# A change to a kernel

A Trainium2 kernel in raw Bass. Each change is traced through the code before it is run; then its result is given, and at the end why.

## The inputs

From the reference program:

~~~python
D_MODEL = 1024
BATCH = 1
SEQ = 128
DEPTH = 4
DEC_BATCH = 1
DEC_SEQ = 128
PAST_LEN = 128
GRID_W = 64
MIXER_KINDS = ('attn', 'mlstm', 'gla')
N_MIXERS = 3
EPS = 1e-6
ATT_HEADS = 16
ATT_KV_HEADS = 4
ATT_GROUP = ATT_HEADS // ATT_KV_HEADS
HEAD_DIM = D_MODEL // ATT_HEADS
WINDOW = 128
Q_BLOCK = 128
ROPE_BASE = 10000.0
MLSTM_HEADS = 8
MLSTM_DK = D_MODEL // MLSTM_HEADS
MLSTM_DV = 2 * D_MODEL // MLSTM_HEADS
MLSTM_CHUNK = 64
CONV_W = 3
GLA_HEADS = 4
GLA_DK = D_MODEL // 2 // GLA_HEADS
GLA_DV = D_MODEL // GLA_HEADS
GLA_GATE_RANK = 16
GLA_TAU = 16.0
GLA_CHUNK = 16
N_EXPERTS = 16
N_GROUPS = 4
EXPERTS_PER_GROUP = N_EXPERTS // N_GROUPS
TOP_K = 2
D_EXPERT = D_MODEL // 2
kernel_name = 'hybrid_dit_attn_mlstm_gla_moe_step'
~~~

## The kernel

This version passes the check below. Parts that the changes do not touch are left out, as marked.

~~~python
from contextlib import ExitStack
import numpy as np
import concourse.bass as bass
from concourse import mybir
F32 = mybir.dt.float32
I32 = mybir.dt.int32
ALU = mybir.AluOpType
ACT = mybir.ActivationFunctionType
AX = mybir.AxisListType
P = 128
D = 1024
T = 128
N2 = 2 * T
KD = D // P
DEPTH = 4
EPS = 1e-6
HEADS, KV, HD = 16, 4, 64
MH, MDK, MDV = 8, 128, 256
GH, GDK, GDV = 4, 128, 256
# ... lines 20 to 25 stand in the diff
NB = T // GB
CONST = {}
def constants():
    cols, at = [], 0
    def add(name, a):
        nonlocal at
        full = np.zeros((P, a.shape[1]), np.float32)
        full[:a.shape[0]] = a
        CONST[name] = (at, at + a.shape[1])
        cols.append(full)
        at += a.shape[1]
    i = np.arange(P)
    add("ident", np.eye(P))
    add("ones", np.ones((P, P)))
# ... lines 40 to 42 left out
    pos = np.where(f[:, None] < half, (i // 64)[None, :], (i % 64)[None, :]).astype(np.float32)
    ang = pos * inv.astype(np.float32)[f % nf][:, None]
# ... lines 45 to 72 left out
    add("code_e", np.broadcast_to(np.tile(np.arange(16.0), 3), (P, 48)))
# ... lines 74 to 78 left out
PR = {"n1": 0, "n2": 32, "fin": 64, "cc": 72, "cl": 80, "mg": 88, "gg": 104, "ba": 112,
      "bm": 128, "conv": 320, "n0": 368}
NPR = 384
def plan_chunks():
    chunks = []
    mod = lambda l, lo, hi: [("mod", l, c) for c in range(lo, hi)]
    chunks += mod(0, 0, 4)
    chunks += [("qkv", 0, 2)] + mod(0, 4, 8) + [("qkv", 0, 0)] + mod(0, 8, 12) + [("qkv", 0, 1)] + mod(1, 0, 8)
    chunks += [("wo", 0, 0), ("wo", 0, 1)]
    for l in range(DEPTH):
        if l == 1:
            for c in range(12):
                chunks += [("min", 1, c)] + (mod(2, c, c + 1) if c < 8 else [])
            chunks += [("c0", 1, 0)] + [("mout", 1, (c, r)) for c in range(2) for r in range(2)]
        if l == 2:
            for c in range(6):
                chunks += [("gin", 2, c)] + (mod(3, 2 * c, 2 * c + 2) if c < 4 else [])
            chunks += [("s0", 2, 0)] + [("gout", 2, c) for c in range(2)]
        if l == 3:
# ... lines 98 to 104 stand in the diff
def mod_count(l, c):
    return 14 * l + c + 1 + (c > 3) + (c > 9)
WARM = (8, 2, 8, 4, 8, 1)
UNITS = [(0, c) for c in range(4, 12)] + [(1, c) for c in range(4)]
# ... lines 109 to 115 left out
STEP = {name: (sem, i + 1) for sem, names in STEPS.items() for i, name in enumerate(names)}
def program(nc, I, O):
    with ExitStack() as ctx:
        def sb(name, shape, dt=F32):
            return ctx.enter_context(nc.sbuf_tensor(name, shape, dt))
        sems = {}
        def S(name):
            name = STEP[name][0] if name in STEP else name
            if name not in sems:
                sems[name] = ctx.enter_context(nc.semaphore(name))
            return sems[name]
        PS = ctx.enter_context(nc.psum_tensor("PS", [P, 8, 512], F32))
        ring = sb("ring", [P, RING, 8, 512])
        CN = sb("consts", [P, NCONST])
        PRM = sb("prm", [P, NPR])
        X = sb("X", [P, KD, N2])
        H = sb("H", [P, KD, N2])
        SQ = sb("SQ", [P, KD, N2])
        RS = sb("RS", [P, 2, N2])
        MC = sb("MC", [P, 2, 96])
        CS = sb("CS", [P, KD, 32])
        RW = sb("RW", [P, KD, NE])
        RB = sb("RB", [P, NE])
        SK = sb("SK", [P, 2, HEADS])
# ... lines 140 to 146 stand in the diff
        def shaped(v, shape):
            if len(shape) == 2:
                return v.rearrange("p (a b) -> p a b", a=shape[0])
            if len(shape) == 3:
# ... lines 151 to 154 left out
        def ar(at, *shape):
            n = int(np.prod(shape))
            assert at + n <= ARN, (at, shape)
            return shaped(arena[:, at:at + n], shape)
        def sq(at, *shape):
            return shaped(SQ[:, :, :].rearrange("p a b -> p (a b)")[:, at:at + int(np.prod(shape))], shape)
        def sm(at, *shape):
            return shaped(small[:, at:at + int(np.prod(shape))], shape)
        def c_(name):
            a, b = CONST[name]
            return CN[:, a:b]
        def prm(name, n, off=0):
            return PRM[:, PR[name] + off:PR[name] + off + n]
        def bank(b, lo=0, hi=512):
            return PS[:, b, lo:hi]
        def mod_col(l, v, k, s):
            j = (v * 8 + k) * 2 + s
            return MC[:, l % 2, j:j + 1]
        def last(ap, n):
            return ap.unsqueeze(len(ap.shape)).broadcast_to(list(ap.shape) + [n])
        def mid(ap, n):
# ... lines 176 to 195 stand in the diff
        KDUP = ar(2560, KV, 3, T)
        KC = ar(4096, 512)
        VL = ar(4608, 256)
        CV = ar(4864, 256)
# ... lines 200 to 213 left out
        mRAW = sq(0, 4, N2)
        mROW = sq(1024, 4, N2)
        mSC, mEM = sm(0, N2), sm(256, N2)
        mAC = sm(512, 2, 40)
        mQS = H[:, :, :].rearrange("p a b -> p (a b)").rearrange("p (d h t) -> p d h t", d=2, h=MH)
# ... lines 219 to 240 left out
        def serial(eng):
            count = {}
            def run(ins, sem):
                sem = STEP[sem][0] if sem in STEP else sem
                ins.then_inc(S(sem), 1)
                count[sem] = count.get(sem, 0) + 1
                eng.wait_ge(S(sem), count[sem])
            return run
        def wait(eng, sem, v):
            if not isinstance(v, int) or v > 0:
                eng.wait_ge(S(sem), v)
        def after(eng, name):
            eng.wait_ge(S(name), STEP[name][1])
        def landed(pe, n, i=0):
            pe.wait_ge(S(f"landed{n % RING}"), 16 * (n // RING + 1) + 16 * i)
            return slot_view(CHUNKS[n][0], n % RING)
        def slot_view(kind, slot):
            v = ring[:, slot].rearrange("p a b -> p (a b)")
            if kind in ("wd", ):
                return v.rearrange("p (k n) -> p k n", k=4)
            if kind == "c0":
                return v.rearrange("p (k n) -> p k n", k=32)
            if kind == "s0":
                return v[:, 0:2048].rearrange("p (k n) -> p k n", k=8)
            return ring[:, slot]
        def used(n):
            kind, l, c = CHUNKS[n]
            a = l // 3
            return {"mod": lambda: ("mod_rows", 12 * l + c + 1),
                    "qkv": lambda: ("a_kv", 2 * a + 2) if c == 2 else ("a_q", 8 * a + 4 * c + 4),
                    "wo": lambda: ("a_y", 8 * a + 4 * c + 4),
                    "min": lambda: [("l_qk", 4 * c + 4), ("l_v", 2 * c - 6), ("l_o", 4 * c - 28)][c // 4],
                    "c0": lambda: ("l_h", MH),
                    "mout": lambda: ("l_y", 4 * c[0] + 4) if c[1] else ("l_y0", c[0] + 1),
# ... lines 275 to 283 stand in the diff
            if kind == "mod":
                return cols(I["w_mod"][l], c)
            if kind == "qkv":
                return cols(I[f"attn{l}_w_qkv"], c)
            if kind == "wo":
                return cols(I[f"attn{l}_w_o"], c)
            if kind == "min":
                return cols(I["mlstm1_w_in"], c)
            if kind == "mout":
                return cols(I["mlstm1_w_out"], c[0], c[1])
            if kind == "gin":
                return cols(I["gla2_w_in"], c)
            if kind == "gout":
                return cols(I["gla2_w_out"], c)
            if kind == "c0":
                return I["state_mlstm_C_1"][0].rearrange("d h (j p) k -> p (d h j) k", p=P)
            if kind == "s0":
                return I["state_gla_S_2"][0].rearrange("d h k v -> k (d h) v")
            return expert_weights(kind, l, c)
        def expert_weights(kind, l, e):
            return I["moe_" + kind][l, bass.ds(e, 1)].rearrange("o (p k) n -> p (o k) n", p=P)
# ... lines 305 to 310 left out
        def _(sp):
            def load(n):
                kind, l, c = CHUNKS[n]
                if n == 1:
                    sp.wait_ge(S("load_p"), 16 * 12)
                    sp.wait_ge(S("load_x"), 32)
                if n >= RING:
                    wait(sp, *used(n - RING))
                sp.dma_start(slot_view(kind, n % RING), src_of(kind, l, c)).then_inc(S(f"landed{n % RING}"), 16)
            n = 0
            for l in range(DEPTH):
                while n < POS["wg", l, 0]:
# ... lines 323 to 326 left out
                sp.wait_ge(S("x"), KD * (2 * l + 2))
                sp.wait_ge(S("out"), (32, 80, 112, 144)[l])
                def weight(j, p, par, i):
                    kind = CHUNKS[n + j][0]
                    sem, count = used(n + j)
                    step = 2
                    slot = (n + j) % RING
                    if j < 2:
                        sp.wait_ge(S(f"landed{slot}"), 16 * ((n + j) // RING + par) + 32 * i)
                        dst = EXTRA[j] if par else slot_view(kind, slot)
# ... lines 337 to 343 stand in the diff
                    for par in range(2):
                        for j in range(6):
                            weight(j, 2 * i + par, par, i)
                n += 3 * NE
                sp.wait_ge(S("table"), l + 1)
                nx = sp.value_load(EXI[0:1, 16:17], min_val=0, max_val=8)
                before = sp.value_load(EXI[0:1, 17:18], min_val=1, max_val=64)
                with sp.If(nx > 0):
                    for j in range(3):
                        wait(sp, *used(n - 6 + 2 * j))
                    with sp.Fori(0, nx) as i:
                        e = sp.value_load(EXI[0:1, bass.ds(i, 1)], min_val=0, max_val=NE - 1)
                        sp.wait_ge(S("x_down"), before + i)
                        for j, w in enumerate(("wg", "wu", "wd")):
                            sp.dma_start(slot_view(w, (n - 6 + 2 * j) % RING), expert_weights(w, l, e)).then_inc(S(f"x_landed{j}"), 16)
                sp.wait_ge(S("x_down"), before + nx)
            sp.wait_ge(S("y_sb"), 4)
            sp.dma_start(O["y_prompt"][0], XR[:, 0]).then_inc(S("out"), 16)
            sp.dma_start(O["y_sample"][0], XR[:, 1]).then_inc(S("out"), 16)
            sp.wait_ge(S("out"), 16 * (4 + 3 + 2 + 2))
            for j in range(2):
                sp.wait_ge(S(f"out_C{j}"), 16 * MH)
        @block.gpsimd
        def _(pool):
# ... lines 368 to 371 left out
            for d in range(2):
                for g in range(2):
                    at = 16 * d + 8 * g
                    pool.dma_start(WGT[:, :, g, 32 * d:32 * d + 8], gates[:, :, at:at + 8]).then_inc(S("load_g"), 16)
                    pool.dma_start(BGT[32 * d:32 * d + 8, g:g + 1],
# ... lines 377 to 382 stand in the diff
            for d in range(2):
                for h in range(MH):
                    r = 8 * d + h
                    pool.tensor_copy(mN0[:, r, 32 * d + h:32 * d + h + 1], prm("n0", 1, r)).then_inc(S("n0"), 1)
            pool.wait_ge(S("x"), KD * 4)
            pool.memset(WA1, 0.0).then_inc(S("pad"), 1)
# ... lines 389 to 398 stand in the diff
            A = nc.scalar.activation
            def load(dst, src, sem):
                act.dma_start(dst, src).then_inc(S(sem), 16)
            load(CN[:, :], I["consts"], "load_c")
# ... lines 403 to 417 left out
            for a, l in enumerate((0, 3)):
# ... lines 419 to 557 left out
            def gla():
                after(act, "g_u")
                run(A(gU, PS[0:64, 4, 0:N2], ACT.Copy), "g_u_sb")
                def qk(m):
                    act.wait_ge(S("g_qk"), m + 1)
                    dst = (gQ if m < 4 else gK)[:, 2 * (m % 4):2 * (m % 4) + 2]
# ... lines 564 to 580 left out
                for i in range(2 * NB):
                    d, blk, lo, hi = gla_block(i)
# ... lines 583 to 592 left out
                for h in range(GH):
                    act.wait_ge(S("g_o"), h + 1)
                    v = bank(h).rearrange("p (j n) -> p j n", j=2)
                    run(A(gOG[:, 2 * h:2 * h + 2], v, ACT.Copy), "g_os")
# ... lines 597 to 600 left out
                run(A(mROW[0:8, 1], PS[0:8, 6, 0:N2], ACT.Sqrt, bias=c_("eps")[0:8], scale=1.0 / GDV), "g_root")
                for i in range(4):
                    act.wait_ge(S("g_s"), i + 1)
                    run(A(gSO[:, 2 * i:2 * i + 2], bank(i).rearrange("p (a b) -> p a b", a=2), ACT.Copy), "g_s_sb")
                for d in range(2):
                    load(O["S"][0, d].rearrange("h k v -> k h v"), gSO[:, 4 * d:4 * d + 4], "out")
            def moe(l):
                act.wait_ge(S("logitT"), l + 1)
                run(A(RT[0:NE, 0:N2], PS[0:NE, 5, 0:N2], ACT.Copy), "logitT_sb")
                run(A(RT[0:1, 480:481], eps1, ACT.Sigmoid), "scalar")
                act.wait_ge(S("logit"), l + 1)
                run(A(RT[:, 256:288], bank(4, 0, 32), ACT.Sigmoid), "score")
                for b in range(4):
                    if l + 1 < DEPTH and b < 3:
                        mod(l + 1, 9 + b)
# ... lines 616 to 645 stand in the diff
                with act.If(nx > 0):
                    with act.Fori(0, nx) as i:
                        act.wait_ge(S("x_up"), before + i)
                        evac(SG[0:64], PS[0:64, 4], ACT.Silu, "x_silu", before + i)
                        act.wait_ge(S("x_down"), before + i + 1)
                        evac(YS[0:64, 0:512], PS[0:64, 4], ACT.Copy, "x_part", before + i)
                        evac(YS[0:64, 512:1024], PS[0:64, 5], ACT.Copy, "x_ys", before + i)
            for c in range(4):
                mod(0, c)
            for l in range(DEPTH):
# ... lines 656 to 663 left out
                moe(l)
            norm(2 * DEPTH)
            for k in range(KD):
                act.wait_ge(S("xn"), KD * 2 * DEPTH + k + 1)
                run(A(H[:, k], H[:, k], ACT.Copy, scale=prm("fin", 1, k)), "h0")
# ... lines 669 to 673 left out
        def _(pe):
            mm, tp = pe.matmul, pe.transpose
            def group(out, pairs, sem=None, first=True, final=True, fill=None):
# ... lines 677 to 681 left out
                if sem:
                    ins.then_inc(S(sem), 1)
# ... lines 684 to 689 left out
            pe.nop().then_inc(S("x_down"), 1)
            pe.nop().then_inc(S("x_scatter"), 1)
# ... lines 692 to 702 left out
            def mod_rows(l, c):
                w = landed(pe, POS["mod", l, c])
                if l or c:
                    before = (l, c - 1) if c else (l - 1, 11)
                    pe.wait_ge(S("mod"), mod_count(*before))
# ... lines 708 to 711 left out
            def mod_cols(l, c):
                pe.wait_ge(S("mod_sb"), 12 * l + c + 1)
                rows = MPW if l and c >= 8 else MP[l]
# ... lines 715 to 717 left out
            def sumsq(n):
                pe.wait_ge(S("mod"), mod_count(0, 3) if n == 0 else mod_count((n + 1) // 2, 7) if n % 2 and n < 7 else mod_count(min(n // 2, 3), 11))
                for k in range(KD):
                    pe.wait_ge(S("sq"), KD * n + k + 1)
# ... lines 722 to 815 left out
            def out_proj(sem, base, n0, src, r):
                for c in range(2):
                    w = landed(pe, n0 + c)
                    for m in range(4 * c, 4 * c + 4):
                        if m >= 4:
                            pe.wait_ge(S("x"), KD * (r + 1) + m - 3)
                        group(bank(m % 4, 0, N2), zip(tile(w, m % 4), [src[:, k] for k in range(KD)]), sem)
            def mlstm():
# ... lines 824 to 877 left out
                pe.wait_ge(S("n0"), 16)
# ... lines 879 to 899 left out
                for h in range(MH):
                    wait(pe, "l_c_sb", h - 1)
                    for j in range(2):
                        at = MDV * h + P * j
# ... lines 904 to 911 left out
                tp(PS[0:16, 4, 128:256], mNS, ident).then_inc(S("l_nT"), 1)
# ... lines 913 to 919 left out
                for h in range(MH):
                    wait(pe, "l_hq", h - 3)
                    for j in range(2):
                        at = MDV * h + P * j
# ... lines 924 to 953 left out
            def gla():
# ... lines 955 to 984 left out
                for i in range(2 * NB):
# ... lines 986 to 989 left out
                    d, blk, lo, hi = gla_block(i)
# ... lines 991 to 1011 left out
                for h in range(GH):
                    for j in range(2):
                        at = GDV * h + P * j
# ... lines 1015 to 1044 left out
            def moe(l):
                n0 = POS["wg", l, 0]
# ... lines 1047 to 1049 left out
                for k in range(KD):
                    h_ready(n, k)
                    ins = mm(PS[0:NE, 5, 0:N2], RW[:, k], H[:, k], start=(k == 0), stop=(k == KD - 1))
                ins.then_inc(S("logitT"), 1)
                for s in range(2):
                    for c in range(2):
                        for k in range(4 * c, 4 * c + 4):
                            ins = tp(bank(2 * s + c, P * (k % 4), P * (k % 4) + P), H[:, k, T * s:T * s + T], ident)
                        ins.then_inc(S("ht"), 1)
                pe.wait_ge(S("logitT_sb"), l + 1)
                for s in range(2):
                    ins = tp(bank(4, NE * s, NE * s + NE), RT[0:NE, T * s:T * s + T], ident[0:NE, 0:NE])
# ... lines 1062 to 1065 left out
                        mod_cols(l + 1, c)
                warm(WARM[3] if l + 1 < DEPTH else WARM[4])
                pe.wait_ge(S("routed"), l + 1)
                M = RT[:, 384:416].rearrange("p (s e) -> p s e", s=2)
# ... lines 1070 to 1096 stand in the diff
                        ins = tp(bank(b, P * f, P * f + P), HID[:, P * f:P * f + P], ident)
                    ins.then_inc(S(sem), 1)
                def down(ws, j, b):
                    for f in range(4):
# ... lines 1101 to 1172 stand in the diff
                mod_rows(0, c)
                mod_cols(0, c)
            for l in range(DEPTH):
                sumsq(2 * l)
# ... lines 1177 to 1187 left out
                moe(l)
            sumsq(2 * DEPTH)
            for c in range(2):
                pe.wait_ge(S("h0"), KD * 2 * DEPTH + 4 * c + 4)
                for s in range(2):
                    for k in range(4 * c, 4 * c + 4):
                        ins = tp(bank(2 * s + c, P * (k % 4), P * (k % 4) + P), H[:, k, T * s:T * s + T], ident)
                    ins.then_inc(S("yT"), 1)
        @block.vector
        def _(v):
# ... lines 1198 to 1204 stand in the diff
                v.wait_ge(S("xT"), b + 1)
                for k in (2 * b, 2 * b + 1):
                    run(v.tensor_copy(X[:, k], bank(b, N2 * (k % 2), N2 * (k % 2) + N2)), "x")
            v.wait_ge(S("load_b"), 48)
            def mod(l, c):
# ... lines 1210 to 1212 left out
                if c in (3, 9):
                    vec, g = (1, "n1") if c == 3 else (4, "n2")
                    mv = m[:, 8 * vec:8 * vec + 8]
                    run(stt(mv, mv, 1.0, last(prm(g, 8, 8 * l), 2), ALU.add, ALU.mult), "mod")
            def norm(n, l=None, vec=None):
# ... lines 1218 to 1220 left out
                def xn(k):
                    tt(H[:, k], X[:, k], RS[:, 1], ALU.mult).then_inc(S("xn"), 1)
                xn(0)
                for k in range(KD):
                    if k + 1 < KD:
                        xn(k + 1)
                    if l is not None:
                        v.wait_ge(S("xn"), KD * n + k + 1)
                        ts(H[:, k, T:N2], H[:, k, T:N2], mod_col(l, vec + 1, k, 1), mod_col(l, vec, k, 1), ALU.mult, ALU.add).then_inc(S("h1"), 1)
            def residual(sem, base, l, vec, src):
                for m in range(KD):
                    if sem:
                        v.wait_ge(S(sem), base + m + 1)
                    y = src(m)
                    stt(X[:, m, 0:T], y[:, 0:T], mod_col(l, vec, m, 0), X[:, m, 0:T], ALU.mult, ALU.add)
                    stt(X[:, m, T:N2], y[:, T:N2], mod_col(l, vec, m, 1), X[:, m, T:N2], ALU.mult, ALU.add).then_inc(S("x"), 1)
# ... lines 1237 to 1278 left out
            def mlstm():
# ... lines 1280 to 1290 left out
                def both(dst, src, init, op1, ones_=ones):
                    for d in range(2):
                        for s in range(2):
                            rows = slice(32 * d, 32 * d + 8)
# ... lines 1295 to 1363 left out
            def gla():
# ... lines 1365 to 1385 left out
                def diff(i):
                    d, blk, lo, hi = gla_block(i)
# ... lines 1388 to 1396 left out
                for i in range(2 * NB):
                    if i + 1 < 2 * NB:
                        diff(i + 1)
                    d, blk, lo, hi = gla_block(i)
# ... lines 1401 to 1439 left out
            def moe(l):
                def two(at, n=NE):
                    return RT[:, at:at + 2 * n].rearrange("p (s e) -> p s e", s=2)
                def flat(at, n):
                    return RT[:, at:at + n]
                def go(ins, sem="dve"):
                    run(ins, sem)
                sc, sel, M, cmb, rk = two(256), two(288), two(384), two(416), two(448)
# ... lines 1448 to 1451 left out
                lo = RT[:, 528:544].rearrange("p (g a) -> p g a", a=2)
# ... lines 1453 to 1462 left out
                def best(src, prio, n, out, s0):
                    mx, eq = flat(s0, 2), flat(s0 + 8, 2 * n).rearrange("p (s e) -> p s e", s=2)
# ... lines 1465 to 1467 left out
                    go(v.tensor_reduce(mx, eq, AX.X, ALU.max))
                    go(tt(out, eq, last(mx, n), ALU.is_equal))
                gm = flat(572, 8).rearrange("p (s g) -> p s g", s=2)
                best(t1.rearrange("p (s g) -> p s g", s=2), c_("gprio"), NG, gm, 600)
                big = flat(584, 8)
                go(ts(big, flat(572, 8), 1.0, 1e30, ALU.subtract, ALU.mult))
                sg = RT[:, 288:320].rearrange("p (g e) -> p g e", e=EPG)
                go(tt(sg, sg, last(flat(572, 8), EPG), ALU.mult))
                go(tt(sg, sg, last(big, EPG), ALU.add))
                oh1, oh2 = two(640), two(672)
                best(sel, c_("prio"), NE, oh1, 720)
                if l + 1 < DEPTH:
                    mod(l + 1, 10)
                go(stt(sel, oh1, -2e30, sel, ALU.mult, ALU.add))
                best(sel, c_("prio"), NE, oh2, 720)
                go(tt(M, oh1, oh2, ALU.add), "routed")
                if l + 1 < DEPTH:
                    mod(l + 1, 11)
                go(tt(cmb, M, sc, ALU.mult))
                ws = flat(800, 2)
                go(v.tensor_reduce(ws, cmb, AX.X, ALU.add))
                go(v.reciprocal(ws, ws))
# ... lines 1490 to 1508 stand in the diff
                def by_k(hid):
# ... lines 1510 to 1546 stand in the diff
                    go(v.memset(cum, 0.0), "dve")
                go(ts(fx[:, 17:18], cum, 1.0, None, ALU.add), "dve")
# ... lines 1549 to 1564 stand in the diff
                with v.If(nx > 0):
# ... lines 1566 to 1586 stand in the diff
                v.wait_ge(S("x_scatter"), before + nx)
                residual(None, 0, l, 5, lambda m: bank(m // 2, N2 * (m % 2), N2 * (m % 2) + N2))
            for c in range(4):
                mod(0, c)
            for l in range(DEPTH):
# ... lines 1592 to 1596 left out
                moe(l)
# ... lines 1598 to 1617 left out
~~~

## The check

Each version is built for the chip and then run in the instruction-level simulator with its race detector on. The run must end, and the outputs must be finite and agree with the reference within bounds. A version can fail by a data race, a semaphore race, a deadlock, NaN or inf, wrong values, a read of memory that it has not written, or a refusal by the build. The simulator fills memory that was never written with NaN and refuses most reads of bytes that still belong to an earlier tile.

## Change 1, to the kernel above

~~~diff
--- before.py
+++ after.py
@@ -20,6 +20,7 @@
 NE, NG, EPG = 16, 4, 4
 FE = 512
 SLOTS = 64
+DENSE = 4 * T
 NPAIR = NE // 2
 RING = 6
 GB = 32
@@ -98,7 +99,7 @@
             chunks += [("qkv", 3, c) for c in (2, 0, 1)] + [("wo", 3, c) for c in range(2)]
         if l + 1 < DEPTH:
             chunks += mod(l + 1, 8, 12)
-        chunks += [(w, l, p + NPAIR * e) for p in range(NPAIR) for w in ("wg", "wu", "wd") for e in range(2)]
+        chunks += [(w, l, 2 * p + e) for p in range(NPAIR) for w in ("wg", "wu", "wd") for e in range(2)]
     return chunks
 CHUNKS = plan_chunks()
 POS = {chunk: n for n, chunk in enumerate(CHUNKS)}
@@ -140,7 +141,7 @@
         WGT = sb("WGT", [P, KD, 2, 40])
         BGT = sb("BGT", [40, 2])
         M0 = sb("M0", [40, 2])
-        EXI = sb("EXI", [1, 24], I32)
+        EXI = sb("EXI", [1, 48], I32)
         small = sb("small", [P, 640])
         ARN = 17800
         arena = sb("arena", [P, ARN])
@@ -176,20 +177,24 @@
             return ap.unsqueeze(1).broadcast_to([ap.shape[0], n, ap.shape[1]])
         ident, ones = c_("ident"), c_("ones")
         BANKS = ((4, 5), (6, 7))
+        GBANK = (0, 1, 2, 3, 6, 7, 4, 5)
         XR = ar(0, 2, 1024)
         PT = ar(4096, 3, P)
-        HT = ar(0, 2, 1024)
-        XG = ar(3072, KD, P)
-        SG = ar(4096, FE)
-        HID = ar(4608, FE)
-        HTS = ar(5120, FE // P, P)
-        WTS = ar(2048, 2, 320)
-        YS = ar(6144, 1024)
-        PB = ar(7168, 2, 2, SLOTS)
-        WB = ar(7424, 2, 2, SLOTS)
-        RT = ar(7680, 1920)
+        XD = ar(0, KD, DENSE + SLOTS)
+        SG = ar(4608, FE)
+        HID = ar(5120, FE)
+        HTS = ar(5632, FE // P, P)
+        WTS = ar(6144, 2, N2)
+        WB = ar(6656, 2, 2, SLOTS)
+        RT = ar(6912, 1920)
+        HT = sq(0, 2, 1024)
+        XG = sq(0, 2, KD, P)
+        hflat = H[:, :, :].rearrange("p a b -> p (a b)")
+        YS = hflat[:, 0:1024]
+        PD = hflat[:, 0:1024].rearrange("p (s q) -> p s q", s=2)
+        PLACE = hflat[:, 1024:1536]
         EXTRA = [ar(9608 + 4096 * e, 8, 512) for e in range(2)]
-        MPW = ar(6144, 512)
+        MPW = ar(8832, 512)
         MP = [ar(16000, 512), ar(16000, 512), ar(12288, 512), ar(15360, 512)]
         QT = ar(0, 8, N2)
         KR = ar(2048, 2, N2)
@@ -275,9 +280,9 @@
                     "gin": lambda: ("g_qk", 4 * c + 4) if c < 2 else ("g_v", 2 * c - 2) if c < 4 else ("g_r", 4 * c - 12),
                     "s0": lambda: ("g_o", GH),
                     "gout": lambda: ("g_y", 4 * c + 4),
-                    "wg": lambda: ("up", 2 * (NPAIR * l + c % NPAIR) + 1),
-                    "wu": lambda: ("up", 2 * (NPAIR * l + c % NPAIR) + 2),
-                    "wd": lambda: ("down", 2 * (NPAIR * l + c % NPAIR) + 2)}[kind]()
+                    "wg": lambda: ("up", 2 * (NPAIR * l + c // 2) + 1),
+                    "wu": lambda: ("up", 2 * (NPAIR * l + c // 2) + 2),
+                    "wd": lambda: ("down", 2 * (NPAIR * l + c // 2) + 2)}[kind]()
         def src_of(kind, l, c):
             def cols(w, j, r=0):
                 return w.rearrange("(k p) n -> p k n", p=P)[:, 8 * r:8 * r + 8, 512 * j:512 * j + 512]
@@ -337,7 +342,7 @@
                     else:
                         sp.wait_ge(S(sem), count - step + step * par + 2 * step * i)
                         dst = slot_view(kind, slot)
-                    sp.dma_start(dst, expert_weights(kind, l, p + NPAIR * (j % 2))).then_inc(S(f"landed{slot}"), 16)
+                    sp.dma_start(dst, expert_weights(kind, l, 2 * p + j % 2)).then_inc(S(f"landed{slot}"), 16)
                 for j in range(6):
                     weight(j, 1, 1, 0)
                 with sp.Fori(1, NPAIR // 2) as i:
@@ -377,6 +382,23 @@
                                    I["mlstm1_b_gates"][at:at + 8].rearrange("(h o) -> h o", o=1)).then_inc(S("load_g"), 16)
                 pool.dma_start(M0[32 * d:32 * d + 8, 1:2], I["state_mlstm_m_1"][0, d].rearrange("(h o) -> h o", o=1)).then_inc(S("load_g"), 16)
             pool.dma_start(RW[:], I["router_w"].rearrange("(k p) n -> p k n", p=P)).then_inc(S("load_g"), 16)
+            def moe(l):
+                n0 = NPAIR * l
+                pool.wait_ge(S("ht"), 4 * (l + 1))
+                pool.tensor_copy(PLACE[:, 0:N2], c_("slot1")).then_inc(S("place"), 1)
+                pool.tensor_scalar(PLACE[:, N2:DENSE], c_("slot1"), float(N2), None, ALU.add).then_inc(S("place"), 1)
+                pool.memset(XD[:, :, DENSE:DENSE + SLOTS], 0.0).then_inc(S("place"), 1)
+                pool.wait_ge(S("place"), 3 * (l + 1))
+                pool.wait_ge(S("offs"), l + 1)
+                pool.wait_ge(S("xd_act"), 4 * (l + 1))
+                pool.wait_ge(S("xd_dve"), 4 * (l + 1))
+                for p in range(NPAIR):
+                    if p >= 2:
+                        pool.wait_ge(S("up"), 2 * (n0 + p) - 2)
+                    for e in range(2):
+                        at = pool.value_load(EXI[0:1, 18 + 2 * p + e:19 + 2 * p + e], min_val=0, max_val=DENSE)
+                        pool.tensor_copy(XG[:, p % 2, :, SLOTS * e:SLOTS * e + SLOTS], XD[:, :, bass.ds(at, SLOTS)]).then_inc(S("xg"), 1)
+            moe(0)
             pool.wait_ge(S("x"), KD * 3)
             pool.memset(mN0, 0.0).then_inc(S("pad"), 1)
             pool.wait_ge(S("pad"), 5)
@@ -389,10 +411,13 @@
             pool.wait_ge(S("pad"), 6)
             for d in range(2):
                 pool.dma_start(WA1[:, :, 32 * d:32 * d + 16], I["gla2_w_a1"][d].rearrange("(k p) n -> p k n", p=P)).then_inc(S("load_a"), 16)
+            moe(1)
             pool.wait_ge(S("x"), KD * 5)
             pool.wait_ge(S("out"), 80)
             for d in range(2):
                 pool.dma_start(WA2[32 * d:32 * d + 16, :], I["gla2_w_a2"][d]).then_inc(S("load_a2"), 16)
+            moe(2)
+            moe(3)
         @block.scalar
         def _(act):
             run = serial(act)
@@ -616,30 +641,29 @@
                     act.wait_ge(S("ht"), 4 * l + b + 1)
                     rows = HT[:, b // 2].rearrange("t (k p) -> t p k", k=KD)[:, 64 * (b % 2):64 * (b % 2) + 64]
                     run(A(rows, bank(b).rearrange("t (p k) -> t p k", k=KD), ACT.Copy), "ht_sb")
+                for j in range(0, KD, 2):
+                    act.wait_ge(S("gather"), KD * l + j + 1)
+                    run(A(XD[:, j, 0:DENSE], bank(GBANK[j]), ACT.Copy), "xd_act")
                 def evac(dst, src, func, sem, value):
                     A(dst, src, func).then_inc(S(sem), 1)
                     act.wait_ge(S(sem), value)
-                def wts(n, par, b):
-                    act.wait_ge(S("turn_w"), n + 1)
-                    evac(WTS[:, par, 0:N2 + 1], bank(b, 0, N2 + 1), ACT.Copy, "wts", n + 1)
-                def pair(n, par, more=True):
+                def pair(n, par):
                     here = BANKS[par]
                     act.wait_ge(S("up"), 2 * n + 1)
                     evac(SG, bank(here[0]), ACT.Silu, "silu", n + 1)
-                    if more:
-                        wts(n + 1, 1 - par, here[1])
+                    act.wait_ge(S("turn_w"), n + 1)
+                    evac(WTS[:, par], bank(here[1], 0, N2), ACT.Copy, "wts", n + 1)
                     for j in range(2):
                         act.wait_ge(S("down"), 2 * n + j + 1)
                         evac(YS[:, 512 * j:512 * j + 512], bank(here[j]), ACT.Copy, "ys", 2 * n + j + 1)
                 n0 = NPAIR * l
-                wts(n0, 0, BANKS[0][0])
                 pair(n0, 0)
                 pair(n0 + 1, 1)
                 with act.Fori(1, NPAIR // 2 - 1) as i:
                     pair(2 * i + n0, 0)
                     pair(2 * i + (n0 + 1), 1)
                 pair(n0 + 6, 0)
-                pair(n0 + 7, 1, False)
+                pair(n0 + 7, 1)
                 act.wait_ge(S("table"), l + 1)
                 nx = act.value_load(EXI[0:1, 16:17], min_val=0, max_val=8)
                 before = act.value_load(EXI[0:1, 17:18], min_val=1, max_val=64)
@@ -1070,27 +1094,24 @@
                 mm(bank(5, 0, NE), c_("lt"), M[:, 0], start=True, stop=True)
                 mm(bank(5, NE, 2 * NE), c_("lt"), M[:, 1], start=True, stop=False)
                 mm(bank(5, NE, 2 * NE), ones, M[:, 0], start=False, stop=True)
-                mm(PS[0:1, 5, 32:48], ones[:, 0:1], M[:, 0], start=True, stop=False)
-                mm(PS[0:1, 5, 32:48], ones[:, 0:1], M[:, 1], start=False, stop=True).then_inc(S("rank"), 1)
+                mm(bank(5, 32, 48), ones, M[:, 0], start=True, stop=False)
+                mm(bank(5, 32, 48), ones, M[:, 1], start=False, stop=True).then_inc(S("rank"), 1)
                 pe.wait_ge(S("ht_sb"), 4 * (l + 1))
-                def pick(out, rows, onehot, first, final):
-                    return mm(out, rows, onehot, start=first, stop=final, skip_group_check=True)
-                def gather(banks, sem, rows=P):
-                    for k in range(KD):
-                        for s in range(2):
-                            ins = pick(bank(banks[k // 4], P * (k % 4), P * (k % 4) + rows), HT[:, s, P * k:P * k + P],
-                                       PB[:, s].rearrange("p e t -> p (e t)")[:, 0:rows], s == 0, s == 1)
-                    ins.then_inc(S(sem), 1)
+                def gather():
+                    for s in range(2):
+                        pe.wait_ge(S("pd"), 2 * l + s + 1)
+                        for k in range(KD):
+                            ins = mm(bank(GBANK[k]), HT[:, s, P * k:P * k + P], PD[:, s], start=(s == 0), stop=(s == 1), skip_group_check=True)
+                            if s:
+                                ins.then_inc(S("gather"), 1)
                 def turn_w(b, sem, rows=P):
                     for s in range(2):
-                        tp(PS[0:rows, b, T * s:T * s + T], PB[:, s].rearrange("p e t -> p (e t)")[:, 0:rows], ident)
-                    for s in range(2):
-                        ins = mm(PS[0:rows, b, N2:N2 + 1], WB[:, s].rearrange("p e t -> p (e t)")[:, 0:rows], ones[:, 0:1], start=(s == 0), stop=(s == 1))
+                        ins = tp(PS[0:rows, b, T * s:T * s + T], WB[:, s].rearrange("p e t -> p (e t)")[:, 0:rows], ident)
                     ins.then_inc(S(sem), 1)
-                def up(ws, b, sem):
+                def up(xg, ws, b, sem):
                     for k in range(KD):
                         for e, w in enumerate(ws):
-                            ins = mm(PS[64 * e:64 * e + 64, b, :], XG[:, k, 64 * e:64 * e + 64], w[:, k], start=(k == 0), stop=(k == KD - 1))
+                            ins = mm(PS[64 * e:64 * e + 64, b, :], xg[:, k, 64 * e:64 * e + 64], w[:, k], start=(k == 0), stop=(k == KD - 1))
                     ins.then_inc(S(sem), 1)
                 def turn_h(b, sem):
                     for f in range(4):
@@ -1101,72 +1122,68 @@
                         for e, w in enumerate(ws):
                             ins = mm(PS[64 * e:64 * e + 64, b, :], HTS[:, f, 64 * e:64 * e + 64], w[:, f, 512 * j:512 * j + 512], start=(f == 0), stop=(f == 3))
                     return ins
-                def scatter(par, sem, first=False, rows=P):
-                    for t in range(8):
-                        ins = pick(bank(t // 2, N2 * (t % 2), N2 * (t % 2) + N2), YS[0:rows, P * t:P * t + P], WTS[0:rows, par, 0:N2],
-                                   first and t % 2 == 0, True)
-                    ins.then_inc(S(sem), 1)
-                def pair(n, par, i, first=False, more=True):
-                    here, there = BANKS[par], BANKS[1 - par]
+                def scatter(par, tiles, first=False, rows=P):
+                    for t in tiles:
+                        ins = mm(bank(t // 2, N2 * (t % 2), N2 * (t % 2) + N2), YS[0:rows, P * t:P * t + P], WTS[0:rows, par],
+                                 start=first and t % 2 == 0, stop=True, skip_group_check=True)
+                    return ins
+                def pair(n, par, i):
+                    here = BANKS[par]
+                    first = isinstance(i, int) and i == 0
+                    opens = isinstance(i, int) and i == 1
                     pe.wait_ge(S("xg"), 2 * n + 2)
                     for g in range(2):
                         ws = [landed(pe, n0 + 2 * g + e, i) for e in range(2)]
-                        up(EXTRA if g == 0 and par else ws, here[g], "up")
+                        up(XG[:, par], EXTRA if g == 0 and par else ws, here[g], "up")
                     if not first:
                         pe.wait_ge(S("ys"), 2 * n)
-                        scatter(1 - par, "scatter", first=(isinstance(i, int) and i == 1))
+                        scatter(1 - par, range(4), opens)
                     pe.wait_ge(S("hid"), n + 1)
                     turn_h(here[0], "turn_h")
-                    if more:
-                        pe.wait_ge(S("pw"), 8 * n + 16)
-                        turn_w(here[1], "turn_w")
-                        gather(there, "gather")
+                    pe.wait_ge(S("pw"), 4 * n + 4)
+                    turn_w(here[1], "turn_w")
+                    if not first:
+                        scatter(1 - par, range(4, 8), opens).then_inc(S("scatter"), 1)
                     pe.wait_ge(S("hts"), n + 1)
                     ws = [landed(pe, n0 + 4 + e, i) for e in range(2)]
                     down(ws, 0, here[0]).then_inc(S("down"), 1)
-                    if more:
-                        pe.wait_ge(S("wts"), n + 2)
+                    pe.wait_ge(S("wts"), n + 1)
                     down(ws, 1, here[1]).then_inc(S("down"), 1)
                 q0 = NPAIR * l
                 if l + 1 < DEPTH:
                     pe.wait_ge(S("mod"), mod_count(l + 1, 11))
                 warm(WARM[5])
-                pe.wait_ge(S("pw"), 8 * q0 + 4)
-                gather(BANKS[1], "gather")
-                pe.wait_ge(S("pw"), 8 * (q0 + 1))
-                turn_w(BANKS[0][0], "turn_w")
-                pe.wait_ge(S("wts"), q0 + 1)
-                pair(q0, 0, 0, first=True)
+                gather()
+                pair(q0, 0, 0)
                 pair(q0 + 1, 1, 1)
                 with pe.Fori(1, NPAIR // 2 - 1) as i:
                     pair(2 * i + q0, 0, 2 * i)
                     pair(2 * i + (q0 + 1), 1, 2 * i + 1)
                 pair(q0 + 6, 0, 6)
-                pair(q0 + 7, 1, 7, more=False)
+                pair(q0 + 7, 1, 7)
                 pe.wait_ge(S("ys"), 2 * (q0 + 8))
-                scatter(1, "scatter")
+                scatter(1, range(8)).then_inc(S("scatter"), 1)
                 pe.wait_ge(S("table"), l + 1)
                 nx = pe.value_load(EXI[0:1, 16:17], min_val=0, max_val=8)
                 before = pe.value_load(EXI[0:1, 17:18], min_val=1, max_val=64)
                 with pe.If(nx > 0):
                     with pe.Fori(0, nx) as i:
-                        pe.wait_ge(S("x_pw"), before + i)
-                        gather((6, 7), "x_gather", 64)
+                        pe.wait_ge(S("x_pw"), 2 * before + 2 * i + 1)
                         turn_w(5, "x_turn_w", 64)
                         pe.wait_ge(S("x_xg"), before + i)
                         pe.wait_ge(S("x_wts"), before + i)
                         for j in range(2):
                             pe.wait_ge(S(f"x_landed{j}"), 16 * before + 16 * i)
-                            up([slot_view("wg", (n0 + 42 + 2 * j) % RING)], 4 + j, ("x_up", "x_up2")[j])
+                            up(XG[:, 0], [slot_view("wg", (n0 + 42 + 2 * j) % RING)], 4 + j, ("x_up", "x_up2")[j])
                         pe.wait_ge(S("x_hid"), before + i)
                         turn_h(6, "x_turn_h")
                         pe.wait_ge(S("x_hts"), before + i)
                         pe.wait_ge(S("x_landed2"), 16 * before + 16 * i)
-                        down([slot_view("wd", (n0 + 46) % RING)], 0, 4)
-                        down([slot_view("wd", (n0 + 46) % RING)], 1, 5).then_inc(S("x_down"), 1)
-                        pe.wait_ge(S("scatter"), q0 + 8)
+                        ws = [slot_view("wd", (n0 + 46) % RING)]
+                        down(ws, 0, 4)
+                        down(ws, 1, 5).then_inc(S("x_down"), 1)
                         pe.wait_ge(S("x_ys"), before + i)
-                        scatter(0, "x_scatter", rows=64)
+                        scatter(0, range(8), rows=64).then_inc(S("x_scatter"), 1)
             for c in range(4):
                 if c == 0:
                     pe.wait_ge(S("x"), 8)
@@ -1198,7 +1215,6 @@
             run = serial(v)
             tt, ts, stt = v.tensor_tensor, v.tensor_scalar, v.scalar_tensor_tensor
             run(v.memset(PT, 0.0), "zero_rows")
-            v.nop().then_inc(S("x_p"), 3)
             after(v, "prmT")
             run(v.tensor_copy(PRM[:, :], bank(4, 0, NPR)), "prm")
             for b in range(4):
@@ -1490,19 +1506,31 @@
                 go(tt(cmb, cmb, last(ws, NE), ALU.mult))
                 v.wait_ge(S("rank"), l + 1)
                 go(stt(rk, bank(5, 0, 2 * NE).rearrange("p (s e) -> p s e", s=2), 1.0, M, ALU.add, ALU.mult))
-                cnt = RT[0:1, 804:820]
-                go(v.tensor_copy(cnt, PS[0:1, 5, 32:48]))
+                cnt, cum_e, off = RT[:, 804:820], RT[:, 976:992], RT[:, 992:1008]
+                go(v.tensor_copy(cnt, bank(5, 32, 48)))
+                go(v.tensor_tensor_scan(cum_e, ones[:, 0:16], cnt, 0.0, ALU.mult, ALU.add))
+                go(tt(off, cum_e, cnt, ALU.subtract))
+                pos, at = two(1840), two(1880)
+                go(tt(at, M, mid(off, 2), ALU.mult))
+                go(tt(pos, rk, at, ALU.add))
+                far, near = RT[:, 1872:1874], RT[:, 1874:1876]
+                go(v.tensor_reduce(far, pos, AX.X, ALU.max))
+                go(v.tensor_reduce(near, pos, AX.X, ALU.add))
+                go(tt(near, near, far, ALU.subtract))
+                v.wait_ge(S("place"), 3 * (l + 1))
+                for s in range(2):
+                    go(ts(PD[:, s], PLACE, far[:, s:s + 1], None, ALU.is_equal))
+                    go(stt(PD[:, s], PLACE, near[:, s:s + 1], PD[:, s], ALU.is_equal, ALU.add), "pd")
+                go(v.tensor_copy(EXI[0:1, 18:34], off[0:1]), "offs")
                 S1 = c_("slot1")
-                def slots(e, s, y, lo, weighted):
+                def slots(e, s, y, lo):
                     r, c = [t[:, s, e:e + 1] if isinstance(e, int) else t[:, s, bass.ds(e, 1)] for t in (rk, cmb)]
-                    if weighted:
-                        return ts(WB[:, s, y], lo, r, c, ALU.is_equal, ALU.mult)
-                    return ts(PB[:, s, y], lo, r, None, ALU.is_equal)
+                    return ts(WB[:, s, y], lo, r, c, ALU.is_equal, ALU.mult)
                 def weights(p, n):
                     wait(v, "turn_w", n)
-                    for j in range(8):
-                        slots(p + NPAIR * (j // 2 % 2), j % 2, j // 2 % 2, S1[:, 0:SLOTS], j >= 4).then_inc(S("pw"), 1)
-                    v.wait_ge(S("pw"), 8 * n + 8)
+                    for j in range(4):
+                        slots(2 * p + j // 2, j % 2, j // 2, S1[:, 0:SLOTS]).then_inc(S("pw"), 1)
+                    v.wait_ge(S("pw"), 4 * n + 4)
                 def copy(dst, src, sem, value):
                     v.tensor_copy(dst, src).then_inc(S(sem), 1)
                     v.wait_ge(S(sem), value)
@@ -1510,37 +1538,34 @@
                     return hid.rearrange("s (k q) -> s q k", k=FE // P)
                 def row(x):
                     return x.rearrange("s (q k) -> s q k", k=FE // P)
-                def xg(n, banks):
-                    v.wait_ge(S("gather"), n + 1)
-                    for j in range(2):
-                        copy(XG[:, 4 * j:4 * j + 4], bank(banks[j]).rearrange("p (k t) -> p k t", k=4), "xg", 2 * n + j + 1)
-                def pair(n, par, more=True):
-                    here, there = BANKS[par], BANKS[1 - par]
+                def pair(n, par):
+                    here = BANKS[par]
                     v.wait_ge(S("up"), 2 * n + 2)
                     v.wait_ge(S("silu"), n + 1)
-                    v.wait_ge(S("wts"), n + 1)
-                    stt(by_k(HID), row(SG), WTS[:, par, N2:N2 + 1], row(bank(here[1])), ALU.mult, ALU.mult).then_inc(S("hid"), 1)
+                    tt(by_k(HID), row(SG), row(bank(here[1])), ALU.mult).then_inc(S("hid"), 1)
                     v.wait_ge(S("hid"), n + 1)
                     v.wait_ge(S("turn_h"), n + 1)
                     copy(HTS, bank(here[0]).rearrange("p (f t) -> p f t", f=4), "hts", n + 1)
-                    if more:
-                        xg(n + 1, there)
                 n0 = NPAIR * l
+                for j in range(1, KD, 2):
+                    v.wait_ge(S("gather"), KD * l + j + 1)
+                    go(v.tensor_copy(XD[:, j, 0:DENSE], bank(GBANK[j])), "xd_dve")
                 weights(0, n0)
-                xg(n0, BANKS[1])
-                weights(1, n0 + 1)
                 fl, cu = RT[0:1, 832:880], RT[0:1, 880:928]
                 for b in range(3):
-                    go(ts(RT[0:1, 832 + 16 * b:848 + 16 * b], cnt, 64.0 * (b + 1), None, ALU.is_gt), "dve")
+                    go(ts(RT[0:1, 832 + 16 * b:848 + 16 * b], cnt[0:1], 64.0 * (b + 1), None, ALU.is_gt), "dve")
                 go(v.tensor_tensor_scan(cu, ones[0:1, 0:48], fl, 0.0, ALU.mult, ALU.add), "dve")
                 go(tt(fl, fl, cu, ALU.mult), "dve")
                 eq = RT[0:1, 1024:1408].rearrange("p (j i) -> p j i", j=8)
                 ec = RT[0:1, 1408:1792].rearrange("p (j i) -> p j i", j=8)
                 go(tt(eq, mid(fl, 8), last(c_("j1")[0:1], 48), ALU.is_equal), "dve")
-                fx = RT[0:1, 1792:1816]
-                for j, code in enumerate(("code_e", "code_b")):
-                    go(tt(ec, eq, mid(c_(code)[0:1], 8), ALU.mult), "dve")
-                    go(v.tensor_reduce(fx[:, 8 * j:8 * j + 8], ec, AX.X, ALU.add), "dve")
+                fx = RT[0:1, 1792:1834]
+                first = RT[0:1, 928:976]
+                go(tt(first.rearrange("p (b e) -> p b e", b=3), c_("code_b")[0:1].rearrange("p (b e) -> p b e", b=3), mid(off[0:1], 3), ALU.add), "dve")
+                for at, code in ((0, c_("code_e")[0:1]), (8, c_("code_b")[0:1]), (34, first)):
+                    go(tt(ec, eq, mid(code, 8), ALU.mult), "dve")
+                    go(v.tensor_reduce(fx[:, at:at + 8], ec, AX.X, ALU.add), "dve")
+                go(v.tensor_copy(EXI[0:1, 34:42], fx[:, 34:42]), "dve")
                 go(v.tensor_copy(fx[:, 16:17], cu[:, 47:48]), "dve")
                 cum = sm(632, 8)[0:1, 0:1]
                 if l == 0:
@@ -1549,16 +1574,17 @@
                 go(tt(cum, cum, cu[:, 47:48], ALU.add), "dve")
                 go(v.tensor_copy(EXI[0:1, 0:18], fx[:, 0:18]), "table")
                 pair(n0, 0)
+                weights(1, n0 + 1)
+                pair(n0 + 1, 1)
                 weights(2, n0 + 2)
-                pair(n0 + 1, 1)
-                weights(3, n0 + 3)
                 with v.Fori(1, NPAIR // 2 - 1) as i:
                     pair(2 * i + n0, 0)
+                    weights(2 * i + 1, 2 * i + (n0 + 1))
+                    pair(2 * i + (n0 + 1), 1)
                     weights(2 * i + 2, 2 * i + (n0 + 2))
-                    pair(2 * i + (n0 + 1), 1)
-                    weights(2 * i + 3, 2 * i + (n0 + 3))
                 pair(n0 + 6, 0)
-                pair(n0 + 7, 1, False)
+                weights(7, n0 + 7)
+                pair(n0 + 7, 1)
                 nx = v.value_load(EXI[0:1, 16:17], min_val=0, max_val=8)
                 before = v.value_load(EXI[0:1, 17:18], min_val=1, max_val=64)
                 v.wait_ge(S("scatter"), n0 + 8)
@@ -1566,21 +1592,18 @@
                     with v.Fori(0, nx) as i:
                         e = v.value_load(EXI[0:1, bass.ds(i, 1)], min_val=0, max_val=NE - 1)
                         lo = v.value_load(EXI[0:1, bass.ds(i + 8, 1)], min_val=64, max_val=192)
+                        at = v.value_load(EXI[0:1, bass.ds(i + 34, 1)], min_val=0, max_val=DENSE)
                         v.wait_ge(S("x_scatter"), before + i)
-                        for j in range(4):
-                            ins = slots(e, j % 2, 0, S1[:, bass.ds(lo, SLOTS)], j >= 2).then_inc(S("x_p" if j < 3 else "x_pw"), 1)
-                            if j < 3:
-                                v.wait_ge(S("x_p"), 4 * before + 4 * i + j)
-                            else:
-                                v.wait_ge(S("x_pw"), before + i)
+                        slots(e, 0, 0, S1[:, bass.ds(lo, SLOTS)]).then_inc(S("x_pw"), 1)
+                        v.wait_ge(S("x_pw"), 2 * before + 2 * i)
+                        slots(e, 1, 0, S1[:, bass.ds(lo, SLOTS)]).then_inc(S("x_pw"), 1)
+                        v.wait_ge(S("x_pw"), 2 * before + 2 * i + 1)
+                        copy(XG[:, 0, :, 0:SLOTS], XD[:, :, bass.ds(at, SLOTS)], "x_xg", before + i)
                         v.wait_ge(S("x_turn_w"), before + i)
-                        copy(WTS[0:64, 0, 0:N2 + 1], PS[0:64, 5, 0:N2 + 1], "x_wts", before + i)
-                        v.wait_ge(S("x_gather"), before + i)
-                        for j, (sem, count) in enumerate((("x_p", 4 * before + 4 * i + 3), ("x_xg", before + i))):
-                            copy(XG[:, 4 * j:4 * j + 4, 0:64], bank(6 + j).rearrange("p (k t) -> p k t", k=4)[:, :, 0:64], sem, count)
+                        copy(WTS[0:64, 0], PS[0:64, 5, 0:N2], "x_wts", before + i)
                         v.wait_ge(S("x_up2"), before + i)
                         v.wait_ge(S("x_silu"), before + i)
-                        stt(by_k(HID[0:64]), row(SG[0:64]), WTS[0:64, 0, N2:N2 + 1], row(PS[0:64, 5]), ALU.mult, ALU.mult).then_inc(S("x_hid"), 1)
+                        tt(by_k(HID[0:64]), row(SG[0:64]), row(PS[0:64, 5]), ALU.mult).then_inc(S("x_hid"), 1)
                         v.wait_ge(S("x_hid"), before + i)
                         v.wait_ge(S("x_turn_h"), before + i)
                         copy(HTS[:, :, 0:64], bank(6).rearrange("p (f t) -> p f t", f=4)[:, :, 0:64], "x_hts", before + i)
~~~

### Trace

1. The diff in order.
- `DENSE = 4*T` = 512; expert pairs become (2p, 2p+1) in `plan_chunks`, `used` and `weight`.
- `EXI` grows to 48 columns. The arena is relaid: XD, SG, HID, HTS, WTS, WB, RT, MPW. HT and XG go to SQ; YS, PD and PLACE go to H.
- Pool gains `moe(l)`: PLACE, pad memset, XG copies; semaphores `place`, `xg`.
- ACT evacuates the even XD blocks (`xd_act`) and makes WTS inside `pair`.
- PE: counts on all partitions, one dense `gather`, `turn_w` without the weight column, a split `scatter`, the extra loop on `x_pw`.
- DVE: the `x_p` nop is removed; offsets, PD, `offs`, odd XD blocks (`xd_dve`), four `pw` per pair, rewritten extra loop.

2. Layout. XD is 8*576 = 4608 columns, then SG to 5120, HID 5632, HTS 6144, WTS 6656, WB 6912, RT 8832, MPW 9344; EXTRA starts at 9608. Inside RT, `fx` is 1792:1834, `pos` 1840:1872, `far`/`near` 1872:1876, `at` 1880:1912, below 1920; `first` 928:976, `cum_e`/`off` 976:1008, `eq` from 1024. No two overlap. Much of the mixers' use of these arena bytes, and some of the waits for their output DMAs, stand in left-out lines and give no verdict.

3. HT and XG share all 2048 columns of SQ. Can Pool overwrite HT before the gather has read it? Pool waits `xd_act` and `xd_dve` at 4*(l+1). The DVE copy of j=7 waits `gather` at 8l+8, the last gather matmul, so every HT read is finished.

4. PD, PLACE and YS lie in H. PLACE is written after `ht` reaches 4(l+1), and the logits matmuls stand before those transposes; the Trainium skill's TensorE page says matmuls start and complete in program order. DVE writes PD after `place` 3(l+1). YS is first written after `down`, hence after `xg` and the gather. The order holds.

5. Values. `rk` is rank+1 on chosen experts; adding M*off gives positions 1..512. `far` is the maximum and `near` the sum less the maximum. PLACE should hold 1..512, given the `slot1` that already matches `rk`. The 256 tokens give 512 pairs, so columns 0..511 are filled and 512..575 are zeroed. A window at `off` ≤ 512 ends by 576. Rows in the window that belong to later experts get weight zero, since WB compares `rk` of the expert itself.

6. Gather banks. GBANK visits 0,1,2,3,6,7,4,5. Bank 5's reads for `rk` and `cnt` come before `pd` on DVE, and PE waits `pd`. Banks 0 to 3 are released by `ht_sb` 4(l+1). Banks 6 and 7: PE waits `mod`. Each output is 512 fp32, one bank. Pool touches no PSUM. These are legal.

7. Main loop, n = 8l, 8l+1, 8l+4, 8l+7. Pool makes two `xg` per pair, so PE's 2n+2 is met; for p ≥ 2 Pool waits `up` 2(n0+p)-2, exactly pair p-2's two ups, before reusing XG[p%2]. DVE issues `weights` for pair n before `pair` n, four `pw` each, total 4n+4, equal to PE's wait. `weights` waits `turn_w` n, the previous pair's turn. No circular wait appears.

8. Bank reuse inside a pair. `turn_w` writes here[1] after `hid` n+1, when DVE has read it. `down` 0 waits `hts`, `down` 1 waits `wts` n+1. Pair n+2 reuses the banks after pair n+1 waited `ys` 2(n+1), that is, pair n's two evacuations. WTS[par] was last read by the scatter of n-2, which precedes this pair's `turn_w` on PE. Scatter's two halves open banks 0,1 and then 2,3 only at i == 1, and both halves precede `down`, so YS is free. All closed by those lines.

9. `EXI`: DVE writes 18:34 and raises `offs` once a layer; Pool reads 18+2p+e after `offs` l+1. Columns 34:42 are written before the DVE extra loop reads them, with `go` waiting. Fine.

10. Extra loop, semaphore base. `before` comes from EXI[17], which is `cum` + 1; `cum` is zeroed at l == 0, so the first `before` is 1, matching `min_val=1`. With k extra passes done earlier, before + i = k + 1. Simple semaphores with one increment per pass, such as `x_xg` waited at before+i, then start from zero. `x_down` and `x_scatter` start at one through the printed `pe.nop()` lines.

11. The old `x_p` had four increments per pass (three slots and one copy) and waits 4*before+4*i+j. From an initial 3, the first increment of the first pass gives 4 = 4*1+0, so those waits depended on `v.nop().then_inc(S("x_p"), 3)`, now removed. `x_p` itself has no user left. Question: does its successor in this pattern, `x_pw`, have an initial value?

12. New `x_pw`: the first `slots(e, 0, 0, ...)` increments once, then `v.wait_ge(S("x_pw"), 2 * before + 2 * i)`. First pass: the value is 1, the wait is for 2. The only other `x_pw` increment, `slots(e, 1, 0, ...)`, stands after that wait on the same queue. PE waits `2 * before + 2 * i + 1` = 3, while a full pass gives 2. Both waits fit a start value of 1, and the diff adds no such increment.

13. Could an unchanged, left-out line supply it? The old code waited `x_pw` at before+i right after the one increment of a pass. That matches a start of zero; a start of 1 would have let PE's old wait pass before the slots were written. So the value is zero, and DVE waits for 2 with nothing able to raise it. PE then sits at `x_pw` 3, SP at `x_down` before+nx, and ACT at `x_up`.

14. Is the loop entered? It needs `nx > 0`: an expert with more than 64 of the 256 tokens, where the mean is 32. The tokens of one half share their modulation shift and the router picks groups, so loads should be uneven; four layers give several chances. The inputs are not printed, so this stays likely rather than certain. With nx = 0 everywhere, the waits would never run.

15. The rest of that loop: `XD[:, :, ds(at,64)]` uses first = code_b + off, in range; the XG write follows the `scatter` wait at n0+8; WTS[0:64, 0] is read by a scatter gated by `x_ys`. No earlier fault.

16. Weighing: buffers, banks and the main loop close on printed waits. The one fault found is the `x_pw` count, one too high for its start value, which should stop DVE on the first overflow pass. The forecast is a hang, with the doubt resting on whether any expert overflows.

Verdict before the run: it deadlocks (chance of passing: 20 in 100).

### Result

The version deadlocked.

~~~text
DeadlockException: Deadlock detected!
simulate(): machine quiescent with 10 timeline(s) still parked — deadlock:
  Core 0: DVE waits for an instruction of its own.
  The program has branches, so an instruction said to be still to come may never run.
  Core 0: DVE is stuck at I-13449 (FusedRegOps, just before kernel.py:1528): x_pw (Sem232) is 1 and must be >= 2. DVE I-13006 (TensorScalarPtr, kernel.py:1528) adds 1 on each pass of its loop, and DVE is stuck in that loop at I-13449; 1 more instruction would add to it.
  Core 0: PE is stuck at I-9618 (Matmult, kernel.py:1109): x_pw (Sem232) is 1 and must be >= 3. DVE I-13006 (TensorScalarPtr, kernel.py:1528) adds 1 on each pass of its loop, and DVE is stuck in that loop at I-13449; 1 more instruction would add to it.
  Core 0: PL is stuck at I-13113 (EventSemaphore, just after kernel.py:400): barrier_Pool_Activation_PE_DVE_SP_gather (Sem96) is 0 and must be >= 4. DVE I-13108 (Drain, just after kernel.py:1238) would add 1, but comes 42 instructions after I-13449, where DVE is stuck; 3 more instructions would add to it.
  Core 0: SP is stuck at I-870 (EventSemaphore, just before kernel.py:366): x_down (Sem117) is 1 and must be >= 2. PE I-9662 (Matmult, kernel.py:1123) would add 1, but comes 33 instructions after I-9618, where 
~~~

## Trying a fix

Step 12 found this fault: in the first pass `x_pw` stands at 1 against DVE's wait for 2 and PE's for 3. A repair can supply the missing 1; a nop where the `x_p` nop stood fits both waits. The other printed `x_` counts match.

~~~diff
--- before.py
+++ after.py
@@ -1216,4 +1216,5 @@
             tt, ts, stt = v.tensor_tensor, v.tensor_scalar, v.scalar_tensor_tensor
             run(v.memset(PT, 0.0), "zero_rows")
+            v.nop().then_inc(S("x_pw"), 1)
             after(v, "prmT")
             run(v.tensor_copy(PRM[:, :], bank(4, 0, NPR)), "prm")
~~~

With k earlier passes, `before + i` is k+1 and `x_pw` starts the pass at 2k+1. Its two increments give 2k+2 and 2k+3, exactly the waits of DVE and PE. The next pass cannot raise it early, because DVE first waits for `x_scatter`. The remaining risk is a race or wrong value in the overflow pass, which has never run to its end. Its buffers and banks close on printed waits, so a pass is likely. Chance of passing: 88 in 100.

The patched version passed the check.

The run confirms the forecast: the overflow pass now runs to its end and the outputs agree; the patched version was not run on a chip. The patch cures the fault, since the one increment supplies the start value that both engines' waits assume. It gives up no overlap and no part of the change. Lowering the three `x_pw` waits by one, two on DVE and one on PE, would be another place to mend; no run tested that.

## Why change 1 failed

The deciding rule is arithmetic in the code: an engine that waits for a count which only its own later instruction can reach never goes on. Before the change, `x_p` got its offset from `v.nop().then_inc(S("x_p"), 3)`, and `x_pw` rose once per pass against waits at `before + i`, which fit a start of zero.

A chip would hang too whenever `nx > 0` (not run): the Trainium skill's page on debugging hangs lists unsatisfiable semaphore waits as a cause.

The trace in hindsight. The forecast before the first run was right, and by the true cause. Step 12 decided it, and step 13 then ruled out a hidden start value from the old wait at `before + i`.

Step 6 is false where it says "Banks 6 and 7: PE waits `mod`": that wait stands under `if l + 1 < DEPTH`, so layer 3 has none. This did not bear on the result.

Step 14 rested on a guess about uneven loads; the result settles that some layer has `nx > 0`. Step 13's places for PE and SP agree with the message; the printed part does not show its place for ACT. Step 2 left the mixers' use of the arena open. The deadlock does not settle it, but the patched version keeps the same layout and passed, so under this check it is no fault.

To carry over. When a change moves a loop's waits to another semaphore or alters its increments per pass, recompute the first trip from the counter's start value. Where a priming increment goes with the old name, check that the waits on the new one fit its start, by an increment of its own or by lower counts.
